# A change to a kernel

A Trainium2 kernel in raw Bass. Each change is traced through the code before it is run; then its result is given, and at the end why.

## The inputs

From the reference program:

~~~python
D_MODEL = 1024
BATCH = 1
SEQ = 256
DEPTH = 4
N_MIXERS = 3
EPS = 1e-6
N_NORMS = 6
D_FF = 2816
CONV_W = 3
ATT_HEADS = 16
ATT_HD = 64
DILATION_PAIRS = ((128, 1), (512, 4), (2048, 16))
N_GROUPS = len(DILATION_PAIRS)
ATT_BLOCK = 128
ROPE_THETA = 500000.0
ROT_DIM = ATT_HD // 4
ML_HEADS = 4
ML_DQK = 128
ML_DV = D_MODEL // ML_HEADS
ML_CHUNK = 64
ML_PROJ = 2 * ML_HEADS * ML_DQK + 2 * ML_HEADS * ML_DV + 2 * ML_HEADS
N_CONV_LAYERS = (DEPTH + 2) // 3
N_ATTN_LAYERS = (DEPTH + 1) // 3
N_MLSTM_LAYERS = DEPTH // 3
kernel_name = "hybrid_conv_dilattn_mlstm_macaron"
_drawn_inputs = setup_inputs
def setup_inputs(seed: int = 0) -> dict:
    key = jax.random.key(seed)
    ks = jax.random.split(key, 18)
    D = D_MODEL
    def w(k, shape, fan_in):
        return jax.random.normal(k, shape, jnp.float32) * fan_in ** -0.5
    return {
        "x": jax.random.normal(ks[0], (BATCH, SEQ, D), jnp.float32),
        "norm_g": 1.0 + 0.05 * jax.random.normal(ks[1], (DEPTH, N_NORMS, D), jnp.float32),
        "ffn1_wg": w(ks[2], (DEPTH, D, D_FF), D),
        "ffn1_wu": w(ks[3], (DEPTH, D, D_FF), D),
        "ffn1_wd": w(ks[4], (DEPTH, D_FF, D), D_FF),
        "ffn2_wg": w(ks[5], (DEPTH, D, D_FF), D),
        "ffn2_wu": w(ks[6], (DEPTH, D, D_FF), D),
        "ffn2_wd": w(ks[7], (DEPTH, D_FF, D), D_FF),
        "conv_w_in": w(ks[8], (N_CONV_LAYERS, D, 3 * D), D),
        "conv_k": w(ks[9], (N_CONV_LAYERS, CONV_W, D), CONV_W),
        "conv_w_out": w(ks[10], (N_CONV_LAYERS, D, D), D),
        "attn_w_in": w(ks[11], (N_ATTN_LAYERS, D, N_GROUPS * 3 * ATT_HEADS * ATT_HD), D),
        "attn_w_out": w(ks[12], (N_ATTN_LAYERS, ATT_HEADS * ATT_HD, D), ATT_HEADS * ATT_HD),
        "mlstm_w_in": w(ks[13], (N_MLSTM_LAYERS, D, ML_PROJ), D),
        "mlstm_b_i": 0.01 * jax.random.normal(ks[14], (N_MLSTM_LAYERS, ML_HEADS), jnp.float32),
        "mlstm_b_f": jnp.linspace(3.0, 6.0, ML_HEADS, dtype=jnp.float32)[None, :]
                     + 0.01 * jax.random.normal(ks[15], (N_MLSTM_LAYERS, ML_HEADS), jnp.float32),
        "mlstm_w_out": w(ks[16], (N_MLSTM_LAYERS, ML_HEADS * ML_DV, D), ML_HEADS * ML_DV),
    }
def setup_inputs(seed=0):
    import zlib
    import numpy as np
    out = dict(_drawn_inputs(seed))
    spreads = {}
    factors = {'mlstm_b_i': 56.402}
    for name, (base, spread) in spreads.items():
        noise = np.random.default_rng([zlib.crc32(name.encode()), seed]).standard_normal(out[name].shape)
        drawn = base * np.exp(spread * noise) if base else spread * noise
        out[name] = __import__('jax').numpy.asarray(drawn.astype(out[name].dtype))
    for name, factor in factors.items():
        out[name] = (out[name] * factor).astype(out[name].dtype)
    return out
~~~

## The kernel

This version passes the check below. Parts that the changes do not touch are left out, as marked.

~~~python
from contextlib import ExitStack
import concourse.bass as bass
from concourse import mybir
F32 = mybir.dt.float32
F32R = mybir.dt.float32r
ALU = mybir.AluOpType
ACT = mybir.ActivationFunctionType
P = 128
D = 1024
SEQ = 256
TILES = SEQ // P
DEPTH = 4
D_FF = 2816
EPS = 1e-6
KD = D // P
CHUNK = 256
CHUNKS = D_FF // CHUNK
FT = CHUNK // P
PIECE = 2048
RAW = 3
RING = 6
CONV_W = 3
CONV_STEPS = D // 256
GROUPS = ((128, 1), (512, 4), (2048, 16))
NG = len(GROUPS)
HD = 64
ROT = HD // 4
# ... lines 28 to 30 left out
NH = 4
# ... lines 32 to 36 left out
FFN_PIECES = 3 * CHUNKS
OUT_PIECES = 4
CONV_PIECES = 3 * CONV_STEPS + OUT_PIECES
ATT_PIECES = QUARTERS * QP + OUT_PIECES
ML_PIECES = 12 + OUT_PIECES
LAYER_KINDS = ("conv", "att", "ml", "conv")
KINDS = [k for mixer in LAYER_KINDS for k in ("ffn", mixer, "ffn")]
COUNT = {"ffn": FFN_PIECES, "conv": CONV_PIECES, "att": ATT_PIECES, "ml": ML_PIECES}
BASE = [sum(COUNT[k] for k in KINDS[:n]) for n in range(len(KINDS) + 1)]
PIECES = BASE[-1]
SUBLAYERS = len(KINDS)
# ... lines 48 to 53 stand in the diff
        def sb(name, shape, dt=F32):
            return ctx.enter_context(nc.sbuf_tensor(name, shape, dt))
        def sem(name):
            return ctx.enter_context(nc.semaphore(name))
        ps = ctx.enter_context(nc.psum_tensor("ps", [P, 8, 512], F32))
        raw = sb("raw", [P, RAW, PIECE])
        w_high = sb("w_high", [P, RING, PIECE], F32R)
        w_low = sb("w_low", [P, RING, PIECE], F32R)
        x = sb("x", [P, TILES, D])
        xn = sb("xn", [P, TILES, D])
        gain = sb("gain", [P, 2, D])
# ... lines 65 to 70 left out
        xT_high = sb("xT_high", [P, KD, SEQ], F32R)
        xT_low = sb("xT_low", [P, KD, SEQ], F32R)
        ident = sb("ident", [P, P])
# ... lines 74 to 89 left out
        conv_kT = sb("conv_kT", [P, 2, CONV_W, KD])
# ... lines 91 to 99 left out
        oT_hi = sb("oT_hi", [P, KD, SEQ], F32R)
        oT_lo = sb("oT_lo", [P, KD, SEQ], F32R)
        silu = from_region([TILES, CHUNK])
        h = from_region([TILES, CHUNK])
        hT_hi = sb("hT_hi", [P, TILES, CHUNK], F32R)
        hT_lo = sb("hT_lo", [P, TILES, CHUNK], F32R)
        loaded = sem("loaded")
# ... lines 107 to 109 left out
        piece_used = sem("piece_used")
# ... lines 111 to 119 left out
        xT_in_psum = sem("xT_in_psum")
        xT_high_done = sem("xT_high_done")
        xT_split = sem("xT_split")
        gain_landed = sem("gain_landed")
        consts_set = sem("consts_set")
        gu_ready = sem("gu_ready")
        silu_done = sem("silu_done")
        h_ready = sem("h_ready")
        hT_in_psum = sem("hT_in_psum")
        hT_high_done = sem("hT_high_done")
        hT_split = sem("hT_split")
        oT_high_done = sem("oT_high_done")
        oT_split = sem("oT_split")
        c_copied = sem("c_copied")
        pads_zeroed = sem("pads_zeroed")
        cu_ready = sem("cu_ready")
        tap_done = sem("tap_done")
        conv_ready = sem("conv_ready")
# ... lines 138 to 177 left out
        CONSTS = 16 * 10
        used[0] = 0
        c_sb = from_region([2, SEQ])
        cu = from_region([2, SEQ + 2])
# ... lines 182 to 222 left out
        def w_of(sub):
            return BASE[sub]
        def ffn_no(sub):
            return KINDS[:sub].count("ffn")
        def conv_no(sub):
            return KINDS[:sub].count("conv")
# ... lines 229 to 236 stand in the diff
                base[:, (n % 2) * 384 + P:(n % 2) * 384 + 3 * P]
        block = ctx.enter_context(nc.Block())
        @block.sync
        def _(sp):
            for t in range(TILES):
                sp.dma_start(x[:, t, :], x_in[t * P:(t + 1) * P, :]).then_inc(loaded, 16)
            for n in range(RAW):
                sp.dma_start(raw[:, n, :], stream[n]).then_inc(raw_landed[n], 16)
            with sp.Fori(1, PIECES // RAW) as turn:
                for n in range(RAW):
                    sp.wait_ge(piece_split, RAW * turn + n - RAW + 1)
                    sp.dma_start(raw[:, n, :], stream[RAW * turn + n]).then_inc(raw_landed[n], 16)
# ... lines 249 to 256 left out
        def _(pe):
            def products(acc, lh, ll, rh, rl, start, stop):
                nc.tensor.matmul(acc, lh, rh, start=start, stop=False)
                nc.tensor.matmul(acc, lh, rl, start=False, stop=False)
                return nc.tensor.matmul(acc, ll, rh, start=False, stop=stop)
            def weights_ready(p):
                pe.wait_ge(piece_split, p + 1)
            def transpose_x(joint, t):
                pe.wait_ge(xn_ready, TILES * joint + t + 1)
                if joint == 0 and t == 0:
                    pe.wait_ge(loaded, CONSTS)
                for b in range(2):
                    if t == 1:
                        pe.wait_ge(xT_split, 4 * joint + b + 1)
                    for k in range(4):
# ... lines 272 to 313 stand in the diff
                        last.then_inc(piece_used, 1)
# ... lines 315 to 341 stand in the diff
                for t in range(TILES):
                    tok = slice(t * P, (t + 1) * P)
# ... lines 344 to 364 stand in the diff
                for k in range(KD):
                    tok, cols = slice(t * P, (t + 1) * P), slice(k * 256, (k + 1) * 256)
                    last = products(acc, xT_high[:, k, tok], xT_low[:, k, tok], w_high[:, slot, cols],
                                    w_low[:, slot, cols], k == 0, k == KD - 1)
                return last
# ... lines 370 to 383 stand in the diff
                for t in range(TILES):
                    transpose_x(sub, t)
                    x_ready(sub, t)
# ... lines 387 to 406 left out
                def attend(quarter, qs):
# ... lines 408 to 424 left out
                    def times_v(hh):
                        pe.wait_ge(pT_done, QH * quarter + hh + 1)
                        cols = slice(hh * HD, (hh + 1) * HD)
                        rows = slice(hh % 2 * HD, hh % 2 * HD + HD)
                        bank = 6 + hh // 2
# ... lines 430 to 541 left out
        def _(act):
# ... lines 543 to 551 left out
            def high(p, turn=0):
                if p >= PIECES:
                    return
                act.wait_ge(raw_landed[p % RAW], 16 * (p // RAW + 1) + 32 * turn)
                if p >= RING:
                    act.wait_ge(piece_used, p - RING + 1 + RING * turn)
                nc.scalar.activation(w_high[:, p % RING, :], raw[:, p % RAW, :], ACT.Copy).then_inc(piece_high, 1)
            def square_y(joint, t):
                if t == 0:
                    act.wait_ge(y_ready, joint)
                else:
                    act.wait_ge(piece_used, BASE[joint])
                y = ps[:, Y_BANK + 2 * t:Y_BANK + 2 * t + 2, :].rearrange("p a b -> p (a b)")
                nc.scalar.activation(xn[:, t, :], y, ACT.Square, scale=1.0 / 32,
                                     accum_out=mean_y[:, t:t + 1]).then_inc(y_mean, 1)
            def square_x(joint, t):
                if joint:
                    act.wait_ge(x_updated, TILES * (joint - 1) + t + 1)
                else:
                    act.wait_ge(loaded, CONSTS)
                nc.scalar.activation(xn[:, t, :], x[:, t, :], ACT.Square, scale=1.0 / 32,
                                     accum_out=mean_x[:, t:t + 1]).then_inc(x_mean, 1)
            def xT(joint, t):
                for b in range(2):
                    act.wait_ge(xT_in_psum, 4 * joint + 2 * t + b + 1)
# ... lines 577 to 646 stand in the diff
                    def copy_out(i, t):
                        p = w0 + QP * qs + i
                        if t == 0:
                            act.wait_ge(proj_ready, QP * quarter + i + 1)
                        else:
                            act.wait_ge(piece_used, p + 1 + 3 * RING * turn)
                        to = v[:, i // 3, t, :] if i % 3 == 2 else qk[:, i % 2, t, :]
                        nc.scalar.activation(to, ps[:, (2 * i + t) % 4, 0:256], ACT.Copy).then_inc(proj_copied, 1)
                    def copy_qkT(i, t):
                        act.wait_ge(qkT_in_psum, 4 * NG * quarter + 2 * (i // 3 * 2 + i % 3) + t + 1)
                        to = (kT if i % 3 else qT)[:, i // 3, :, t * P:(t + 1) * P]
                        nc.scalar.activation(to, ps[:, 4 + t, 0:2 * P].rearrange("p (j c) -> p j c", j=2),
                                             ACT.Copy).then_inc(qkT_done, 1)
# ... lines 660 to 690 left out
            def mlstm(sub):
# ... lines 692 to 737 left out
                for n in range(NH):
# ... lines 739 to 741 left out
                    high(w0 + 8 + n + 5)
                    if n:
# ... lines 744 to 760 stand in the diff
            nc.vector.memset(ones[:, :], 1.0).then_inc(consts_set, 1)
            def low(p, turn=0):
                if p >= PIECES:
                    return
                dve.wait_ge(piece_high, p + 1 + RING * turn)
                nc.vector.tensor_tensor(w_low[:, p % RING, :], raw[:, p % RAW, :], w_high[:, p % RING, :],
                                        ALU.subtract).then_inc(piece_split, 1)
            def update_x(joint, t):
                n = TILES * (joint - 1) + t + 1
                dve.wait_ge(y_rstd, n)
                dve.wait_ge(gain_landed, 16 * min(1 + 2 * joint, 2 * SUBLAYERS))
                y = ps[:, Y_BANK + 2 * t:Y_BANK + 2 * t + 2, :].rearrange("p a b -> p (a b)")
                nc.vector.scalar_tensor_tensor(out=xn[:, t, :], in0=y, scalar=rstd_y[:, t:t + 1], in1=gain[:, 0, :],
                                               op0=ALU.mult, op1=ALU.mult).then_inc(y_scaled, 1)
                dve.wait_ge(y_scaled, n)
                scale = 0.5 if KINDS[joint - 1] == "ffn" else 1.0
                nc.vector.scalar_tensor_tensor(out=x[:, t, :], in0=xn[:, t, :], scalar=scale, in1=x[:, t, :],
                                               op0=ALU.mult, op1=ALU.add).then_inc(x_updated, 1)
            def pre_norm(joint, t):
                dve.wait_ge(x_rstd, TILES * joint + t + 1)
                if joint == 0:
                    dve.wait_ge(gain_landed, 16)
                nc.vector.scalar_tensor_tensor(out=xn[:, t, :], in0=x[:, t, :], scalar=rstd_x[:, t:t + 1],
                                               in1=gain[:, 1, :], op0=ALU.mult, op1=ALU.mult).then_inc(xn_ready, 1)
            def xT(joint, t):
                for b in range(2):
                    dve.wait_ge(xT_high_done, 4 * joint + 2 * t + b + 1)
                    cols = slice(t * P, (t + 1) * P)
# ... lines 789 to 877 stand in the diff
                    n = 2 * (i // 3 * 2 + i % 3) + t
                    dve.wait_ge(proj_copied, 2 * QP * quarter + 2 * i + t + 1)
# ... lines 880 to 884 left out
                    nc.vector.tensor_tensor(by_cos, q[:, :, 0:ROT], cos, ALU.mult)
                    nc.vector.tensor_tensor(by_sin, q[:, :, 0:ROT], sin, ALU.mult).then_inc(rope_products, 1)
                    dve.wait_ge(rope_products, 4 * NG * quarter + n + 1)
                    half = ROT // 2
# ... lines 889 to 914 left out
                def o_low(quarter, j):
                    dve.wait_ge(oT_high_done, o0 + 2 * quarter + j + 1)
                    at = bass.ds(2 * quarter + j, 1)
# ... lines 918 to 929 left out
            def mlstm(sub):
                w0, o0 = w_of(sub), ot_before(sub)
# ... lines 932 to 934 left out
                for t in range(TILES):
                    step = nc.vector.tensor_tensor(gates[:, t, :], ps[:, 6, t * 2 * NH:(t + 1) * 2 * NH],
# ... lines 937 to 1005 left out
                def o_low(n):
                    dve.wait_ge(oT_high_done, o0 + n + 1)
                    nc.vector.tensor_tensor(oT_lo[:, 2 * n:2 * n + 2, :].rearrange("p a b -> p (a b)"),
                                            ps[:, 4 + n % 2, :], oT_hi[:, 2 * n:2 * n + 2, :].rearrange("p a b -> p (a b)"),
                                            ALU.subtract).then_inc(oT_split, 1)
                for n in range(NH):
                    a_of(n)
                    low(w0 + 9 + n)
                for n in range(NH):
                    gated_h(n)
                    low(w0 + 13 + n)
                    if n:
# ... lines 1018 to 1033 stand in the diff
            steps = [0]
            def rstd(to, mean, n, arrived, value, done):
                pool.wait_ge(arrived, value)
                nc.gpsimd.tensor_scalar(mean_eps[:, n:n + 1], mean, EPS, None, ALU.add).then_inc(eps_added, 1)
                steps[0] += 1
                pool.wait_ge(eps_added, steps[0])
                nc.gpsimd.tensor_tensor(to, mean_eps[:, n:n + 1], minus_half[:, :], ALU.pow).then_inc(done, 1)
            def of_y(joint, t):
                rstd(rstd_y[:, t:t + 1], mean_y[:, t:t + 1], t, y_mean, TILES * (joint - 1) + t + 1, y_rstd)
# ... lines 1043 to 1054 stand in the diff
    stream = np.empty((PIECES, P, PIECE), np.float32)
    def columns(m, c, n):
# ... lines 1057 to 1063 stand in the diff
        done[kind] += 1
        if kind == "ffn":
# ... lines 1066 to 1077 stand in the diff
                    stream[p + 3 * s + part] = columns(w["conv_w_in"][n], third * D + 256 * s, 256).reshape(P, PIECE)
            put_out(p + 3 * CONV_STEPS, w["conv_w_out"][n])
        elif kind == "att":
            for quarter in range(QUARTERS):
                for i in range(QP):
                    stream[p + QP * quarter + i] = columns(w["attn_w_in"][n], i * D + 256 * quarter, 256).reshape(P, PIECE)
# ... lines 1084 to 1118 left out
~~~

## The check

Each version is built for the chip and then run in the instruction-level simulator with its race detector on. The run must end, and the outputs must be finite and agree with the reference within bounds. A version can fail by a data race, a semaphore race, a deadlock, NaN or inf, wrong values, a read of memory that it has not written, or a refusal by the build. The simulator fills memory that was never written with NaN and refuses most reads of bytes that still belong to an earlier tile.

## Change 1, to the kernel above

~~~diff
--- before.py
+++ after.py
@@ -48,6 +48,10 @@
 GU_BANK = 0
 T_BANK = 2
 Y_BANK = 4
+def gate_up_piece(c):
+    return {0: 0, 1: 2, 2: 6, CHUNKS - 1: 3 * CHUNKS - 3}.get(c, 3 * c - 1)
+def down_piece(c):
+    return {0: 4, 1: 5, CHUNKS - 2: 3 * CHUNKS - 4, CHUNKS - 1: 3 * CHUNKS - 1}.get(c, 3 * c + 4)
 def build(nc, x_in, gains, stream, gate_w, gate_b, conv_k, ident_in, rope_in, att_mask_in, ml_mask_in,
           tri_in, out):
     with ExitStack() as ctx:
@@ -229,8 +233,13 @@
         OT = {"ffn": 0, "conv": CONV_STEPS, "att": 2 * QUARTERS, "ml": NH}
         def ot_before(sub):
             return sum(OT[k] for k in KINDS[:sub])
-        def interleaved(joint):
-            return joint == 0 or KINDS[joint - 1] == "ffn"
+        HALF_STEPS = 2 * CHUNKS
+        def half_step(n):
+            return {1: (1, 0), 2: (0, 1)}.get(n, (n // 2, n % 2))
+        def after_ffn(joint):
+            return joint > 0 and KINDS[joint - 1] == "ffn"
+        def before_ffn(joint):
+            return joint < SUBLAYERS and KINDS[joint] == "ffn"
         def masked_row(n, t):
             base = xn[:, n // 2, :]
             return base[:, (n % 2) * 384:(n % 2) * 384 + P] if t == 0 else \
@@ -272,42 +281,45 @@
                         f = (4 * b + k) * P
                         last = nc.tensor.transpose(ps[:, T_BANK + b, k * P:(k + 1) * P], xn[:, t, f:f + P], ident[:, :])
                     last.then_inc(xT_in_psum, 1)
-            def x_ready(joint, t):
-                pe.wait_ge(xT_split, 4 * joint + 2 * t + 2)
+            def x_ready(joint, t, half=1):
+                pe.wait_ge(xT_split, 4 * joint + 2 * t + half + 1)
             def ffn(sub):
-                f, w0 = ffn_no(sub), w_of(sub)
-                def gate_up(c, cs, t, turn):
-                    first = 3 * cs - 1 if cs else 0
-                    for half in range(2):
-                        p = w0 + first + half
+                h0, w0 = HALF_STEPS * ffn_no(sub), w_of(sub)
+                def gate_up(cs, t, buf, turn, halves=(0, 1), first_x=False, meanwhile=None):
+                    for half in halves:
+                        p = w0 + gate_up_piece(cs) + half
                         slot = p % RING
                         weights_ready(p + RING * turn)
+                        if first_x:
+                            x_ready(sub, t, half)
                         for k4 in range(4):
                             k = 4 * half + k4
                             tok = slice(t * P, (t + 1) * P)
                             cols = slice(k4 * 512, (k4 + 1) * 512)
-                            last = products(ps[:, GU_BANK + t, :], xT_high[:, k, tok], xT_low[:, k, tok],
+                            last = products(ps[:, GU_BANK + buf, :], xT_high[:, k, tok], xT_low[:, k, tok],
                                             w_high[:, slot, cols], w_low[:, slot, cols], k == 0, k == KD - 1)
+                            if meanwhile and k == meanwhile[0]:
+                                meanwhile[1]()
                         if t == 1:
                             last.then_inc(piece_used, 1)
                     if t == 0:
                         last.then_inc(gu_ready, 1)
-                def transpose_h(c, t):
-                    pe.wait_ge(h_ready, 2 * CHUNKS * f + 2 * c + t + 1)
+                def transpose_h(n, buf):
+                    pe.wait_ge(h_ready, h0 + n + 1)
                     for j in range(FT):
-                        last = nc.tensor.transpose(ps[:, T_BANK + t, j * P:(j + 1) * P], h[:, t, j * P:(j + 1) * P],
+                        last = nc.tensor.transpose(ps[:, T_BANK + buf, j * P:(j + 1) * P], h[:, buf, j * P:(j + 1) * P],
                                                    ident[:, :])
                     last.then_inc(hT_in_psum, 1)
-                def down(c, cs, t, turn):
-                    p = w0 + 3 * (cs + 1) + 1 if cs < CHUNKS - 1 else w0 + FFN_PIECES - 1
+                def down(n, cs, t, buf, turn):
+                    p = w0 + down_piece(cs)
                     slot = p % RING
                     weights_ready(p + RING * turn)
-                    pe.wait_ge(hT_split, 2 * CHUNKS * f + 2 * c + t + 1)
+                    pe.wait_ge(hT_split, h0 + n + 1)
                     for half in range(2):
                         for j in range(FT):
                             cols = slice(j * D + half * 512, j * D + half * 512 + 512)
-                            last = products(ps[:, Y_BANK + 2 * t + half, :], hT_hi[:, t, j * P:(j + 1) * P],
-                                            hT_lo[:, t, j * P:(j + 1) * P], w_high[:, slot, cols],
+                            last = products(ps[:, Y_BANK + 2 * t + half, :], hT_hi[:, buf, j * P:(j + 1) * P],
+                                            hT_lo[:, buf, j * P:(j + 1) * P], w_high[:, slot, cols],
                                             w_low[:, slot, cols], cs == 0 and j == 0,
                                             cs == CHUNKS - 1 and j == FT - 1)
                     if t == 1:
@@ -315,27 +327,52 @@
                     elif cs == CHUNKS - 1:
                         last.then_inc(y_ready, 1)
                 def chunk(c, cs, turn):
-                    gate_up(c, cs, 0, turn)
-                    transpose_h(c - 1, 1)
-                    down(c - 1, cs - 1, 0, turn)
-                    gate_up(c, cs, 1, turn)
-                    transpose_h(c, 0)
-                    down(c - 1, cs - 1, 1, turn)
+                    gate_up(cs, 0, 0, turn)
+                    transpose_h(2 * c - 1, 1)
+                    down(2 * c - 2, cs - 1, 0, 0, turn)
+                    gate_up(cs, 1, 1, turn)
+                    transpose_h(2 * c, 0)
+                    down(2 * c - 1, cs - 1, 1, 1, turn)
+                def first(n, step):
+                    c, t = half_step(n)
+                    if step == "down":
+                        down(n, c, t, n % 2, 0)
+                    elif step == "turn":
+                        transpose_h(n, n % 2)
+                    else:
+                        gate_up(c, t, n % 2, 0, first_x=n in (0, 2),
+                                meanwhile=(5, lambda: transpose_x(sub, 1)) if n == 1 else None)
                 transpose_x(sub, 0)
-                x_ready(sub, 0)
-                gate_up(0, 0, 0, 0)
-                transpose_x(sub, 1)
-                x_ready(sub, 1)
-                gate_up(0, 0, 1, 0)
-                transpose_h(0, 0)
-                chunk(1, 1, 0)
-                with pe.Fori(0, (CHUNKS - 3) // 2) as turn:
-                    chunk(2 * turn + 2, 2, turn)
+                first(0, "gate_up")
+                first(1, "gate_up")
+                first(0, "turn")
+                first(2, "gate_up")
+                first(1, "turn")
+                first(0, "down")
+                first(3, "gate_up")
+                first(2, "turn")
+                first(1, "down")
+                first(4, "gate_up")
+                first(3, "turn")
+                first(2, "down")
+                first(3, "down")
+                first(5, "gate_up")
+                first(4, "turn")
+                with pe.Fori(0, (CHUNKS - 5) // 2) as turn:
                     chunk(2 * turn + 3, 3, turn)
-                chunk(CHUNKS - 1, CHUNKS - 1, 0)
-                transpose_h(CHUNKS - 1, 1)
-                down(CHUNKS - 1, CHUNKS - 1, 0, 0)
-                down(CHUNKS - 1, CHUNKS - 1, 1, 0)
+                    chunk(2 * turn + 4, 4, turn)
+                chunk(CHUNKS - 2, CHUNKS - 2, 0)
+                end = CHUNKS - 1
+                gate_up(end, 0, 0, 0)
+                transpose_h(2 * end - 1, 1)
+                down(2 * end - 2, end - 1, 0, 0, 0)
+                down(2 * end - 1, end - 1, 1, 1, 0)
+                transpose_h(2 * end, 0)
+                gate_up(end, 1, 1, 0, halves=(0,))
+                down(2 * end, end, 0, 0, 0)
+                gate_up(end, 1, 1, 0, halves=(1,))
+                transpose_h(2 * end + 1, 1)
+                down(2 * end + 1, end, 1, 1, 0)
             def project_out(sub):
                 p0 = w_of(sub + 1) - OUT_PIECES
                 pe.wait_ge(oT_split, ot_before(sub + 1))
@@ -344,21 +381,20 @@
                     for q in range(OUT_PIECES):
                         slot = (p0 + q) % RING
                         weights_ready(p0 + q)
-                        for k in range(KD):
-                            cols = slice(k * 256, (k + 1) * 256)
-                            last = products(ps[:, Y_BANK + 2 * t + q // 2, q % 2 * 256:q % 2 * 256 + 256],
-                                            oT_hi[:, k, tok], oT_lo[:, k, tok], w_high[:, slot, cols],
-                                            w_low[:, slot, cols], k == 0, k == KD - 1)
+                        for k4 in range(4):
+                            k, cols = 4 * (q % 2) + k4, slice(k4 * 512, (k4 + 1) * 512)
+                            last = products(ps[:, Y_BANK + 2 * t + q // 2, :], oT_hi[:, k, tok], oT_lo[:, k, tok],
+                                            w_high[:, slot, cols], w_low[:, slot, cols], k == 0, k == KD - 1)
                         if t == 1:
                             last.then_inc(piece_used, 1)
                     if t == 0:
                         last.then_inc(y_ready, 1)
-            def features_first(slot, bank, turned=False):
+            def features_first(slot, bank, lo=0, hi=SEQ):
                 for j in range(2):
                     for k in range(KD):
                         cols = slice(k * 256 + j * P, k * 256 + (j + 1) * P)
-                        last = products(ps[:, bank, j * SEQ:(j + 1) * SEQ], w_high[:, slot, cols],
-                                        w_low[:, slot, cols], xT_high[:, k, :], xT_low[:, k, :],
+                        last = products(ps[:, bank, j * SEQ + lo:j * SEQ + hi], w_high[:, slot, cols],
+                                        w_low[:, slot, cols], xT_high[:, k, lo:hi], xT_low[:, k, lo:hi],
                                         k == 0, k == KD - 1)
                 return last
             def tokens_first(slot, acc, t):
@@ -370,14 +406,21 @@
             def conv(sub):
                 w0 = w_of(sub)
                 for t in range(TILES):
-                    transpose_x(sub, t)
+                    if t == 0:
+                        transpose_x(sub, 0)
                     x_ready(sub, t)
-                with pe.Fori(0, CONV_STEPS // 2) as turn:
-                    for s in range(2):
-                        for part in range(3):
-                            p = w0 + 3 * s + part
-                            weights_ready(p + RING * turn)
-                            features_first(p % RING, 4 * s + part).then_inc(piece_used, 1)
+                    for part in range(3):
+                        weights_ready(w0 + part)
+                        last = features_first((w0 + part) % RING, 4 + part, t * P, (t + 1) * P)
+                        if t == 1:
+                            last.then_inc(piece_used, 1)
+                    if t == 0:
+                        transpose_x(sub, 1)
+                for s in range(1, CONV_STEPS):
+                    for part in range(3):
+                        p = w0 + 3 * s + part
+                        weights_ready(p)
+                        features_first(p % RING, 4 * ((s + 1) % 2) + part).then_inc(piece_used, 1)
                 project_out(sub)
             def attention(sub):
                 w0 = w_of(sub)
@@ -577,70 +620,98 @@
                     nc.scalar.activation(xT_high[:, 4 * b:4 * b + 4, t * P:(t + 1) * P],
                                          ps[:, T_BANK + b, :].rearrange("p (k c) -> p k c", k=4),
                                          ACT.Copy).then_inc(xT_high_done, 1)
-            def joint_part(joint, between):
-                if interleaved(joint):
-                    if joint:
-                        for t in range(TILES):
-                            square_y(joint, t)
-                    if joint < SUBLAYERS:
-                        for t in range(TILES):
-                            square_x(joint, t)
-                        for t in range(TILES):
-                            xT(joint, t)
+            def silu_of(sub, n, cs, t, buf, turn=0):
+                if t == 0:
+                    act.wait_ge(gu_ready, CHUNKS * ffn_no(sub) + cs + 1 + 2 * turn)
                 else:
-                    for t in range(TILES):
-                        square_y(joint, t)
-                        square_x(joint, t)
-                        xT(joint, t)
-                        if t == 0:
-                            between()
+                    act.wait_ge(piece_used, w_of(sub) + gate_up_piece(cs) + 2 + RING * turn)
+                nc.scalar.activation(silu[:, buf, :], ps[:, GU_BANK + buf, 0:CHUNK], ACT.Silu).then_inc(silu_done, 1)
+            def hT(sub, n, buf):
+                act.wait_ge(hT_in_psum, HALF_STEPS * ffn_no(sub) + n + 1)
+                nc.scalar.activation(hT_hi[:, buf, :], ps[:, T_BANK + buf, 0:CHUNK], ACT.Copy).then_inc(hT_high_done, 1)
+            def joint_part(joint):
+                w0, last = w_of(joint), HALF_STEPS - 1
+                if joint:
+                    square_y(joint, 0)
+                if after_ffn(joint):
+                    silu_of(joint - 1, last, CHUNKS - 1, 1, 1)
+                elif joint:
+                    high(w0 + 2)
                 if joint < SUBLAYERS:
-                    act.dma_start(gain[:, 0, :], gains[2 * joint + 1].partition_broadcast(P)).then_inc(gain_landed, 16)
-                    if joint + 1 < SUBLAYERS:
-                        act.dma_start(gain[:, 1, :], gains[2 * joint + 2].partition_broadcast(P)).then_inc(gain_landed, 16)
+                    square_x(joint, 0)
+                if joint == 0:
+                    square_x(joint, 1)
+                    high(0)
+                elif after_ffn(joint):
+                    hT(joint - 1, last, 1)
+                else:
+                    high(w0 + 3)
+                if joint < SUBLAYERS:
+                    xT(joint, 0)
+                if joint == 0:
+                    for p in range(1, 4):
+                        high(p)
+                elif after_ffn(joint):
+                    high(w0 + 3)
+                if joint:
+                    square_y(joint, 1)
+                if joint == SUBLAYERS:
+                    return
+                if joint:
+                    square_x(joint, 1)
+                if before_ffn(joint):
+                    silu_of(joint, 0, 0, 0, 0)
+                xT(joint, 1)
+                act.dma_start(gain[:, 0, :], gains[2 * joint + 1].partition_broadcast(P)).then_inc(gain_landed, 16)
+                if joint + 1 < SUBLAYERS:
+                    act.dma_start(gain[:, 1, :], gains[2 * joint + 2].partition_broadcast(P)).then_inc(gain_landed, 16)
             def ffn(sub):
-                f, w0 = ffn_no(sub), w_of(sub)
-                def silu_of(c, t):
-                    if t == 0:
-                        act.wait_ge(gu_ready, CHUNKS * f + c + 1)
-                    else:
-                        act.wait_ge(piece_used, w0 + (2 if isinstance(c, int) and c == 0 else 3 * c + 1))
-                    nc.scalar.activation(silu[:, t, :], ps[:, GU_BANK + t, 0:CHUNK], ACT.Silu).then_inc(silu_done, 1)
-                def hT(c, t):
-                    act.wait_ge(hT_in_psum, 2 * CHUNKS * f + 2 * c + t + 1)
-                    nc.scalar.activation(hT_hi[:, t, :], ps[:, T_BANK + t, 0:CHUNK], ACT.Copy).then_inc(hT_high_done, 1)
+                w0 = w_of(sub)
+                def first(n):
+                    silu_of(sub, n, *half_step(n), n % 2)
                 def chunk(c, cs, turn):
                     p = w0 + 3 * cs + 2
-                    silu_of(c - 1, 1)
+                    silu_of(sub, 2 * c - 1, cs - 1, 1, 1, turn)
                     high(p, turn)
-                    hT(c - 1, 1)
+                    hT(sub, 2 * c - 1, 1)
                     high(p + 1, turn)
-                    silu_of(c, 0)
+                    silu_of(sub, 2 * c, cs, 0, 0, turn)
                     high(p + 2, turn)
-                    hT(c, 0)
-                silu_of(0, 0)
-                hT(0, 0)
-                chunk(1, 1, 0)
-                with act.Fori(0, (CHUNKS - 3) // 2) as turn:
-                    chunk(2 * turn + 2, 2, turn)
+                    hT(sub, 2 * c, 0)
+                hT(sub, 0, 0)
+                first(1)
+                high(w0 + 4)
+                hT(sub, 1, 1)
+                first(2)
+                high(w0 + 5)
+                high(w0 + 6)
+                hT(sub, 2, 0)
+                first(3)
+                high(w0 + 7)
+                high(w0 + 8)
+                hT(sub, 3, 1)
+                first(4)
+                high(w0 + 9)
+                hT(sub, 4, 0)
+                high(w0 + 10)
+                with act.Fori(0, (CHUNKS - 5) // 2) as turn:
                     chunk(2 * turn + 3, 3, turn)
+                    chunk(2 * turn + 4, 4, turn)
+                chunk(CHUNKS - 2, CHUNKS - 2, 0)
                 chunk(CHUNKS - 1, CHUNKS - 1, 0)
-                silu_of(CHUNKS - 1, 1)
                 high(w0 + FFN_PIECES + 2)
-                hT(CHUNKS - 1, 1)
-                high(w0 + FFN_PIECES + 3)
             def conv(sub):
                 w0, n0 = w_of(sub), CONV_STEPS * conv_no(sub)
-                with act.Fori(0, CONV_STEPS // 2) as turn:
-                    for s in range(2):
-                        p = w0 + 3 * s
-                        act.wait_ge(piece_used, p + 1 + RING * turn)
-                        nc.scalar.activation(c_sb.rearrange("p a b -> p (a b)"), ps[:, 4 * s, :], ACT.Copy).then_inc(c_copied, 1)
-                        high(p + 5, turn)
-                        high(p + 6, turn)
-                        high(p + 7, turn)
-                        act.wait_ge(conv_ready, n0 + s + 1 + 2 * turn)
-                        nc.scalar.activation(oT_hi[:, bass.ds(4 * turn + 2 * s, 2), :], z, ACT.Copy).then_inc(oT_high_done, 1)
+                for s in range(CONV_STEPS):
+                    p = w0 + 3 * s
+                    act.wait_ge(piece_used, p + 1)
+                    nc.scalar.activation(c_sb.rearrange("p a b -> p (a b)"), ps[:, 4 * ((s + 1) % 2), :],
+                                         ACT.Copy).then_inc(c_copied, 1)
+                    high(p + 5)
+                    high(p + 6)
+                    high(p + 7)
+                    act.wait_ge(conv_ready, n0 + s + 1)
+                    nc.scalar.activation(oT_hi[:, 2 * s:2 * s + 2, :], z, ACT.Copy).then_inc(oT_high_done, 1)
             def attention(sub):
                 w0 = w_of(sub)
                 def project(quarter, qs, turn):
@@ -744,17 +815,14 @@
                         o_high(n - 1)
                 o_high(NH - 1)
             program = {"ffn": ffn, "conv": conv, "att": attention, "ml": mlstm}
-            act.wait_ge(loaded, CONSTS)
-            for p in range(4):
-                high(p)
             for sub, kind in enumerate(KINDS):
-                w0 = w_of(sub)
-                after_ffn = sub == 0 or KINDS[sub - 1] == "ffn"
-                joint_part(sub, lambda: high(w0 + 1))
-                for p in range(4 if after_ffn else 2, 5):
-                    high(w0 + p)
+                joint_part(sub)
+                if kind != "ffn":
+                    high(w_of(sub) + 4)
                 program[kind](sub)
-            joint_part(SUBLAYERS, None)
+                if kind != "ffn":
+                    high(w_of(sub + 1) + 1)
+            joint_part(SUBLAYERS)
         @block.vector
         def _(dve):
             nc.vector.memset(minus_half[:, :], -0.5).then_inc(consts_set, 1)
@@ -789,89 +857,113 @@
                     nc.vector.tensor_tensor(xT_low[:, 4 * b:4 * b + 4, cols],
                                             ps[:, T_BANK + b, :].rearrange("p (k c) -> p k c", k=4),
                                             xT_high[:, 4 * b:4 * b + 4, cols], ALU.subtract).then_inc(xT_split, 1)
-            def joint_part(joint, between):
-                if interleaved(joint):
-                    if joint:
-                        for t in range(TILES):
-                            update_x(joint, t)
-                    if joint < SUBLAYERS:
-                        for t in range(TILES):
-                            pre_norm(joint, t)
-                            xT(joint, t)
-                else:
-                    for t in range(TILES):
-                        update_x(joint, t)
-                        pre_norm(joint, t)
-                        xT(joint, t)
-                        if t == 0:
-                            between()
+            def times_up(sub, n, buf):
+                dve.wait_ge(silu_done, HALF_STEPS * ffn_no(sub) + n + 1)
+                nc.vector.tensor_tensor(h[:, buf, :], silu[:, buf, :], ps[:, GU_BANK + buf, CHUNK:2 * CHUNK],
+                                        ALU.mult).then_inc(h_ready, 1)
+            def hT(sub, n, buf):
+                dve.wait_ge(hT_high_done, HALF_STEPS * ffn_no(sub) + n + 1)
+                nc.vector.tensor_tensor(hT_lo[:, buf, :], ps[:, T_BANK + buf, 0:CHUNK], hT_hi[:, buf, :],
+                                        ALU.subtract).then_inc(hT_split, 1)
+            def joint_part(joint):
+                w0, last = w_of(joint), HALF_STEPS - 1
+                if joint:
+                    update_x(joint, 0)
+                if after_ffn(joint):
+                    times_up(joint - 1, last, 1)
+                    hT(joint - 1, last, 1)
+                if joint < SUBLAYERS:
+                    pre_norm(joint, 0)
+                    if joint == 0:
+                        low(0)
+                    xT(joint, 0)
+                if joint == 0:
+                    low(1)
+                elif not after_ffn(joint):
+                    low(w0 + 2)
+                if joint:
+                    update_x(joint, 1)
+                if joint == SUBLAYERS:
+                    return
+                if joint == 0:
+                    pre_norm(joint, 1)
+                    low(2)
+                low(w0 + 3)
+                if before_ffn(joint):
+                    times_up(joint, 0, 0)
+                if joint:
+                    pre_norm(joint, 1)
+                xT(joint, 1)
             def ffn(sub):
-                f, w0 = ffn_no(sub), w_of(sub)
-                def times_up(c, t):
-                    dve.wait_ge(silu_done, 2 * CHUNKS * f + 2 * c + t + 1)
-                    nc.vector.tensor_tensor(h[:, t, :], silu[:, t, :], ps[:, GU_BANK + t, CHUNK:2 * CHUNK],
-                                            ALU.mult).then_inc(h_ready, 1)
-                def hT(c, t):
-                    dve.wait_ge(hT_high_done, 2 * CHUNKS * f + 2 * c + t + 1)
-                    nc.vector.tensor_tensor(hT_lo[:, t, :], ps[:, T_BANK + t, 0:CHUNK], hT_hi[:, t, :],
-                                            ALU.subtract).then_inc(hT_split, 1)
+                w0 = w_of(sub)
                 def chunk(c, cs, turn):
                     p = w0 + 3 * cs + 2
-                    times_up(c - 1, 1)
+                    times_up(sub, 2 * c - 1, 1)
                     low(p, turn)
-                    hT(c - 1, 1)
+                    hT(sub, 2 * c - 1, 1)
                     low(p + 1, turn)
-                    times_up(c, 0)
+                    times_up(sub, 2 * c, 0)
                     low(p + 2, turn)
-                    hT(c, 0)
-                times_up(0, 0)
-                hT(0, 0)
-                chunk(1, 1, 0)
-                with dve.Fori(0, (CHUNKS - 3) // 2) as turn:
-                    chunk(2 * turn + 2, 2, turn)
+                    hT(sub, 2 * c, 0)
+                hT(sub, 0, 0)
+                times_up(sub, 1, 1)
+                low(w0 + 4)
+                hT(sub, 1, 1)
+                times_up(sub, 2, 0)
+                low(w0 + 5)
+                low(w0 + 6)
+                hT(sub, 2, 0)
+                times_up(sub, 3, 1)
+                low(w0 + 7)
+                low(w0 + 8)
+                hT(sub, 3, 1)
+                times_up(sub, 4, 0)
+                low(w0 + 9)
+                hT(sub, 4, 0)
+                low(w0 + 10)
+                with dve.Fori(0, (CHUNKS - 5) // 2) as turn:
                     chunk(2 * turn + 3, 3, turn)
+                    chunk(2 * turn + 4, 4, turn)
+                chunk(CHUNKS - 2, CHUNKS - 2, 0)
                 chunk(CHUNKS - 1, CHUNKS - 1, 0)
-                times_up(CHUNKS - 1, 1)
                 low(w0 + FFN_PIECES + 2)
-                hT(CHUNKS - 1, 1)
-                low(w0 + FFN_PIECES + 3)
             def conv(sub):
                 w0, layer = w_of(sub), conv_no(sub)
                 n0, o0 = CONV_STEPS * layer, ot_before(sub)
                 nc.vector.memset(cu[:, :, 0:2], 0.0).then_inc(pads_zeroed, 1)
                 dve.wait_ge(pads_zeroed, layer + 1)
-                with dve.Fori(0, CONV_STEPS // 2) as turn:
-                    for s in range(2):
-                        p, n = w0 + 3 * s, n0 + s + 2 * turn
-                        low(p + 5, turn)
-                        dve.wait_ge(c_copied, n + 1)
-                        dve.wait_ge(piece_used, p + 2 + RING * turn)
-                        nc.vector.tensor_tensor(cu[:, :, 2:SEQ + 2], c_sb,
-                                                ps[:, 4 * s + 1, :].rearrange("p (j c) -> p j c", j=2),
-                                                ALU.mult).then_inc(cu_ready, 1)
-                        dve.wait_ge(cu_ready, n + 1)
-                        taps = 2 * CONV_W * n
-                        for j in range(CONV_W):
-                            for e in range(2):
-                                k = conv_kT[:, layer, j, bass.ds(4 * turn + 2 * s + e, 1)]
-                                shifted = cu[:, e, CONV_W - 1 - j:CONV_W - 1 - j + SEQ]
-                                if j == 0:
-                                    tap = nc.vector.tensor_scalar(z[:, e, :], shifted, k, None, ALU.mult)
-                                else:
-                                    dve.wait_ge(tap_done, taps + 2 * (j - 1) + e + 1)
-                                    tap = nc.vector.scalar_tensor_tensor(out=z[:, e, :], in0=shifted, scalar=k,
-                                                                         in1=z[:, e, :], op0=ALU.mult, op1=ALU.add)
-                                tap.then_inc(tap_done, 1)
-                        low(p + 6, turn)
-                        dve.wait_ge(piece_used, p + 3 + RING * turn)
-                        dve.wait_ge(tap_done, taps + 2 * CONV_W)
-                        nc.vector.tensor_tensor(z, z, ps[:, 4 * s + 2, :].rearrange("p (j c) -> p j c", j=2),
-                                                ALU.mult).then_inc(conv_ready, 1)
-                        low(p + 7, turn)
-                        dve.wait_ge(oT_high_done, o0 + s + 1 + 2 * turn)
-                        block_at = bass.ds(4 * turn + 2 * s, 2)
-                        nc.vector.tensor_tensor(oT_lo[:, block_at, :], z, oT_hi[:, block_at, :],
-                                                ALU.subtract).then_inc(oT_split, 1)
+                for s in range(CONV_STEPS):
+                    p, n, bank = w0 + 3 * s, n0 + s, 4 * ((s + 1) % 2)
+                    low(p + 5)
+                    dve.wait_ge(c_copied, n + 1)
+                    dve.wait_ge(piece_used, p + 2)
+                    nc.vector.tensor_tensor(cu[:, :, 2:SEQ + 2], c_sb,
+                                            ps[:, bank + 1, :].rearrange("p (j c) -> p j c", j=2),
+                                            ALU.mult).then_inc(cu_ready, 1)
+                    dve.wait_ge(cu_ready, n + 1)
+                    taps = 2 * CONV_W * n
+                    for j in range(CONV_W):
+                        for e in range(2):
+                            k = conv_kT[:, layer, j, 2 * s + e:2 * s + e + 1]
+                            shifted = cu[:, e, CONV_W - 1 - j:CONV_W - 1 - j + SEQ]
+                            if j == 0:
+                                tap = nc.vector.tensor_scalar(z[:, e, :], shifted, k, None, ALU.mult)
+                            else:
+                                dve.wait_ge(tap_done, taps + 2 * (j - 1) + e + 1)
+                                tap = nc.vector.scalar_tensor_tensor(out=z[:, e, :], in0=shifted, scalar=k,
+                                                                     in1=z[:, e, :], op0=ALU.mult, op1=ALU.add)
+                            tap.then_inc(tap_done, 1)
+                    low(p + 6)
+                    dve.wait_ge(piece_used, p + 3)
+                    dve.wait_ge(tap_done, taps + 2 * CONV_W)
+                    nc.vector.tensor_tensor(z, z, ps[:, bank + 2, :].rearrange("p (j c) -> p j c", j=2),
+                                            ALU.mult).then_inc(conv_ready, 1)
+                    if s + 1 < CONV_STEPS:
+                        low(p + 7)
+                    dve.wait_ge(oT_high_done, o0 + s + 1)
+                    nc.vector.tensor_tensor(oT_lo[:, 2 * s:2 * s + 2, :], z, oT_hi[:, 2 * s:2 * s + 2, :],
+                                            ALU.subtract).then_inc(oT_split, 1)
+                low(p + 7)
             def attention(sub):
                 w0, o0 = w_of(sub), ot_before(sub)
                 def rotate(quarter, i, t):
@@ -1018,16 +1110,14 @@
                         o_low(n - 1)
                 o_low(NH - 1)
             program = {"ffn": ffn, "conv": conv, "att": attention, "ml": mlstm}
-            for p in range(4):
-                low(p)
             for sub, kind in enumerate(KINDS):
-                w0 = w_of(sub)
-                after_ffn = sub == 0 or KINDS[sub - 1] == "ffn"
-                joint_part(sub, lambda: low(w0 + 1))
-                for p in range(4 if after_ffn else 2, 5):
-                    low(w0 + p)
+                joint_part(sub)
+                if kind != "ffn":
+                    low(w_of(sub) + 4)
                 program[kind](sub)
-            joint_part(SUBLAYERS, None)
+                if kind != "ffn":
+                    low(w_of(sub + 1) + 1)
+            joint_part(SUBLAYERS)
         @block.gpsimd
         def _(pool):
             pool.wait_ge(consts_set, 1)
@@ -1043,12 +1133,11 @@
             def of_x(joint, t):
                 rstd(rstd_x[:, t:t + 1], mean_x[:, t:t + 1], TILES + t, x_mean, TILES * joint + t + 1, x_rstd)
             for joint in range(SUBLAYERS + 1):
-                order = [(of_y, 0), (of_y, 1), (of_x, 0), (of_x, 1)] if interleaved(joint) else \
-                    [(of_y, 0), (of_x, 0), (of_y, 1), (of_x, 1)]
-                for of, t in order:
-                    if of is of_y and joint == 0 or of is of_x and joint == SUBLAYERS:
-                        continue
-                    of(joint, t)
+                for t in range(TILES):
+                    if joint:
+                        of_y(joint, t)
+                    if joint < SUBLAYERS:
+                        of_x(joint, t)
 def lay_out(inputs):
     import numpy as np
     w = {k: np.asarray(v) for k, v in inputs.items()}
@@ -1057,7 +1146,7 @@
         return m[:, c:c + n].reshape(KD, P, n).transpose(1, 0, 2)
     def put_out(p, m):
         for q in range(OUT_PIECES):
-            stream[p + q] = columns(m, 256 * q, 256).reshape(P, PIECE)
+            stream[p + q] = columns(m, 512 * (q // 2), 512)[:, 4 * (q % 2):4 * (q % 2) + 4].reshape(P, PIECE)
     done = {"ffn": 0, "conv": 0, "att": 0, "ml": 0}
     for sub, kind in enumerate(KINDS):
         p, n = BASE[sub], done[kind]
@@ -1066,12 +1155,11 @@
             name = "ffn1" if sub % 3 == 0 else "ffn2"
             wg, wu, wd = (w[f"{name}_{s}"][sub // 3] for s in ("wg", "wu", "wd"))
             for c in range(CHUNKS):
-                at = p + (3 * c - 1 if c else 0)
+                at = p + gate_up_piece(c)
                 both = np.stack([columns(wg, c * CHUNK, CHUNK), columns(wu, c * CHUNK, CHUNK)], axis=2)
                 for half in range(2):
                     stream[at + half] = both[:, 4 * half:4 * half + 4].reshape(P, PIECE)
-                at = p + (3 * (c + 1) + 1 if c < CHUNKS - 1 else FFN_PIECES - 1)
-                stream[at] = wd[c * CHUNK:(c + 1) * CHUNK].reshape(FT, P, D).transpose(1, 0, 2).reshape(P, PIECE)
+                stream[p + down_piece(c)] = wd[c * CHUNK:(c + 1) * CHUNK].reshape(FT, P, D).transpose(1, 0, 2).reshape(P, PIECE)
         elif kind == "conv":
             for s in range(CONV_STEPS):
                 for part, third in enumerate((1, 2, 0)):
~~~

### Trace

1. The diff, hunk by hunk.
 - New `gate_up_piece`, `down_piece`: piece numbers in `stream`, ring slots `p % RING`.
 - `half_step`, `after_ffn`, `before_ffn` replace `interleaved`; `HALF_STEPS` = 22.
 - PE `x_ready` gains `half`; `gate_up`, `transpose_h`, `down` take `buf` (banks 0-1, 2-3, 4-7) and half-step numbers for `h_ready`, `hT_split`, `piece_used`, `gu_ready`, `y_ready`.
 - PE FFN opening and ending are reordered; `transpose_x(sub, 1)` moves inside a `gate_up`.
 - `project_out`: 512-column groups; `features_first` takes token bounds; `conv` is unrolled, with bank parity changed.
 - ACT and DVE: `joint_part`, `ffn` and `conv` are rewritten; `silu_of`, `hT`, `times_up` move outside `ffn`.
 - Pool: the order becomes y, x per token tile.
 - Host: `put_out` and the FFN layout.

2. Piece map, `CHUNKS` = 11. Gate/up takes 0-1, 2-3, 6-7, 8-9, 11-12, 14-15, 17-18, 20-21, 23-24, 26-27, 30-31. Down takes 4, 5, 10, 13, 16, 19, 22, 25, 28, 29, 32. All of 0..32 appear once, and the host uses the same functions. Closed.

3. Does `piece_used` rise in piece order? PE increments only at t = 1. Opening: half-step 2 is (0,1), pieces 0, 1; half-step 3 is (1,1), pieces 2, 3; `first(2, "down")` 4; `first(3, "down")` 5; half-step 5, pieces 6, 7. Turn 0 of the loop: chunk 3 gives 8, 9, 10 and chunk 4 gives 11, 12, 13. Turn 2 shifts by 12: 20, 21, 22, then 23, 24, 25. Chunk 9 gives 26, 27, 28. Ending: `down(2 * end - 1, ...)` 29, half 0 of the last gate/up 30, half 1 31, last down 32. The order holds, so `high`'s `act.wait_ge(piece_used, p - RING + 1 + RING * turn)` names the right piece.

4. Can the opening stall? Piece 6 needs piece 0 used, which half-step 2 does; ACT issues `high(w0 + 6)` after `first(2)`, whose `silu_of` waits for `w0 + 2` pieces used. PE reaches `gate_up` 4, which wants pieces 6 and 7, only after half-step 3. Piece 7 waits for piece 1 used, also half-step 2. `gu_ready` counts: half-step 0 gives 1, half-step 1 (chunk 1, t = 0) gives 2, and `silu_of` asks for cs + 1 = 1 and 2. In joint 0, ACT splits pieces 0-3 before `silu_of(joint, 0, ...)`, and DVE does `low(0)`..`low(3)` before `times_up(joint, 0, 0)`. No cycle appears.

5. GU banks. Half-step n uses bank n % 2, so its rewrite at n + 2 must follow `times_up(n)`. `first(0, "turn")`, with `pe.wait_ge(h_ready, h0 + n + 1)`, precedes `first(2, "gate_up")`; turn 1 precedes 3, 2 precedes 4, 3 precedes 5, 4 precedes the loop's 6. At the end, turn 19 precedes both halves of half-step 21. These banks are guarded by `h_ready`.

6. In an FFN sublayer banks 2 and 3 have two users: x transposes at `ps[:, T_BANK + b, ...]` and h transposes at `ps[:, T_BANK + buf, ...]`. From FFN to FFN, PE's wait for `hT_split` in the last `down` precedes the next `transpose_x(sub, 0)`, so the old h data has been read. For t = 1, `pe.wait_ge(xT_split, 4 * joint + b + 1)` proves that the t = 0 readers of bank 2 + b are done.

7. Who proves that the t = 1 x data has been read before the first h transpose lands in bank 2? PE's order is: half-step 0; half-step 1 with `meanwhile=(5, lambda: transpose_x(sub, 1))`; k = 6 and 7 of half-step 1; `first(0, "turn")`; then half-step 2.
 In sublayer 0 the x transposes of t = 1 write banks 2 and 3 and raise `xT_in_psum` to 3 and 4. ACT then reads bank 2 for `xT_high` and raises `xT_high_done` to 3; DVE reads it again and raises `xT_split` to 3. Bank 3 raises both to 4.
 The PE instructions between are three products each for k = 6 and 7, with no wait; `weights_ready` for that half was before k = 4. `first_x=n in (0, 2)` gives half-step 1 no `x_ready`.

8. `first(0, "turn")` calls `transpose_h(0, 0)`. Its only wait is `pe.wait_ge(h_ready, h0 + n + 1)`, that is `h_ready` >= 1 in sublayer 0. Does that value imply `xT_split` >= 3? DVE's `joint_part` runs `times_up(joint, 0, 0)` first, later `pre_norm(joint, 1)` when joint is nonzero, and last `xT(joint, 1)`. So `h_ready` = 1 is raised before DVE's t = 1 reads begin. On ACT, `silu_of(joint, 0, 0, 0, 0)` likewise stands before `xT(joint, 1)`. The implication fails for both readers.

9. Could another wait supply it? The x_ready waits for t = 1, `xT_split` >= 3 and then >= 4, belong to half-step 2, issued after `first(0, "turn")`. PE's own wait in `transpose_x(sub, 1)` covers only splits 1 and 2. The removed opening had `x_ready(sub, 1)` before `gate_up(0, 0, 1, 0)` and thus before `transpose_h(0, 0)`; the rewrite reverses that order. PE's h transpose of half-step 0 therefore writes bank 2, columns 0..255, on all 128 partitions, with nothing ordering it after ACT's and DVE's reads of the same columns. The Trainium skill's PSUM page says a TensorE write and a ScalarE or VectorE read in one bank and quadrant at once are a collision, not something the hardware stalls for.
 Bank 3 differs: `transpose_h(1, 1)` follows half-step 2's x_ready at half 1, which needs `xT_split` >= 4.

10. Remaining places, briefly. `project_out` uses `k = 4 * (q % 2) + k4` over 512 columns, matching `put_out`'s column block 512 * (q // 2) and its four rows; each Y bank has one group over q pairs. The conv's step 0 uses banks 4-6 and step 1 banks 0-2, matching ACT's `4 * ((s + 1) % 2)` and DVE's `bank`. Pool's per-tile order matches square_y, square_x per tile on ACT. For joint 0, ACT's two square_x calls also come in that order.

11. Weighing: the piece order, waits and layouts checked hold. The unguarded write of bank 2 by the first h transpose stands in every FFN sublayer, beginning with the first, and holds on every schedule as a missing order, whether or not the timing also corrupts the values. Its consequence in `xT_high` and `xT_low` would be wrong numbers, but the missing order is met earlier. The forecast is a data race in PSUM bank 2.

Verdict before the run: it fails with a data race (chance of passing: 5 in 100).

### Result

The version failed with a data race.

~~~text
PsumBankConflict: PSUM bank conflict (core 0): Activation READ(ps) and the earlier PE WRITE(ps) both use PSUM bank 2, partitions 0-31, and nothing orders them: the earlier instruction is PE instruction #66 and engine Activation is only synchronized with PE instructions through #54.
Prior Instruction I-178 :  PE Matmult out=[dt.float32@ps_set+1152:[[4096, 128], [1, 128]]] in=[dt.float32@ident_set:[[128, 128], [1, 128]], dt.float32@region_set+640:[[8900, 128], [1, 128]]] start_tensor_calc=True stop_tensor_calc=True is_transpose=True tile_size=(128, 128) tile_position=(0, 0)  update:S[hT_in_psum]++1
Current Instruction I-9584 : ACT Activation wait:S[xT_in_psum]>=3 out=[dt.float32r@xT_high_set+128:[[2048, 128], [256, 4], [1, 128]]] in=[dt.float32@ps_set+1024:[[4096, 128], [1, 512]], 0, 1, 0] func=ActivationFunctionType.Copy  update:S[xT_high_done]++1
~~~

## Trying a fix

Step 9 found it: PE #66 is `transpose_h(0, 0)` in bank 2, unordered with ACT's read at `xT_in_psum` >= 3. The repair waits for split 3. `conv` repeats the slip: its t = 0 write of bank 6 precedes `update_x(sub, 1)`; `x_updated` orders it.

~~~diff
--- before.py
+++ after.py
@@ -346,4 +346,5 @@
                 first(0, "gate_up")
                 first(1, "gate_up")
+                x_ready(sub, 1, 0)
                 first(0, "turn")
                 first(2, "gate_up")
@@ -411,4 +412,6 @@
                     x_ready(sub, t)
                     for part in range(3):
+                        if t == 0 and part == 2:
+                            pe.wait_ge(x_updated, TILES * sub)
                         weights_ready(w0 + part)
                         last = features_first((w0 + part) % RING, 4 + part, t * P, (t + 1) * P)
~~~

`xT_split` >= 4 * sub + 3 follows both bank 2 reads, and `x_updated` >= 2 * sub follows both reads of the second y tile. Neither wait closes a cycle: the t = 1 transposes are issued before the first wait, and the update behind the second needs no later PE work. Counts rise on DVE alone. The risk is a further fault in a mixer, partly in left-out lines; a pass is likely. Chance of passing: 85 in 100.

The patched version passed the check.

The pass confirms that the two waits together satisfy the check without a deadlock; the patched version was not run on a chip. The patch cures the fault. The first h transpose gives up its overlap with the bank 2 half of the second tile's x split, while the bank 3 half may still overlap it, and the conv's third part of step 0 its overlap with that tile's update. The bank 6 hunk was not tested alone. "precedes `update_x(sub, 1)`" is too strong: the write may precede it, since nothing orders the two.

## Why change 1 failed

A write by PE into a PSUM bank must be ordered after every read by ACT and DVE of what the bank held before in the quadrants that it writes, and a semaphore orders it only if it is raised after those reads. The rule comes from the message and the PSUM page of the Trainium skill, which says that the chip does not arbitrate, so overlap gives a collision or lost x data (not run). Before the change, `x_ready(sub, 1)` stood before `transpose_h(0, 0)`.

The trace in hindsight. The forecast was right, and steps 7 to 9 decided it. Step 1 is loose: on PE only the waits for `h_ready` and `hT_split` take half-step numbers, while `piece_used`, `gu_ready` and `y_ready` do not. In `down`, `buf` picks only the hT buffer, and banks 4 to 7 still go by `t`. Neither point changes anything in the forecast.

Step 10 compared the conv's bank numbers but did not ask whether bank 6 was free. In change 1, `features_first` for the first token tile writes banks 4 to 6 after only `x_ready(sub, 0)` and `weights_ready` for pieces that the previous FFN has already split, while ACT and DVE may still read bank 6 as y of the second tile. The message does not show this second race. The patched version orders it too, but no run tried it by itself.

To carry over. When a change moves a producer earlier on PE and shares a PSUM bank between two uses, check that the wait before the second use is raised after every earlier reader on ACT and DVE, following the order in which each engine issues them.
